# A change to a kernel

A Trainium2 kernel in raw Bass for eight cores. Each change is traced through the code before it is run; then its result is given, and at the end why.

## The inputs

From the reference program:

~~~python
D_MODEL = 1024
BATCH = 8
SEQ = 4096
DEPTH = 2
GRID_W = 64
CTX_LEN = 256
CHUNK = 128
A_HEADS = 4
A_HEAD_DIM = 128
A_W = A_HEADS * A_HEAD_DIM
B_GROUPS = 4
B_GROUP_DIM = 128
B_W = B_GROUPS * B_GROUP_DIM
AB_IN = 3 * A_W + 2 * B_W
AB_OUT = A_W + B_W
C_HEADS = 16
C_KV_HEADS = 4
C_GROUP = C_HEADS // C_KV_HEADS
C_HEAD_DIM = 64
C_Q_W = C_HEADS * C_HEAD_DIM
C_KV_W = C_KV_HEADS * C_HEAD_DIM
C_IN = 2 * C_Q_W + 2 * C_KV_W
WINDOW = 128
Q_BLOCK = 128
ROPE_BASE = 10000.0
NORM_EPS = 1e-6
NEG_INF = -1e30
N_EVEN = (DEPTH + 1) // 2
N_ODD = DEPTH // 2
def setup_inputs(seed: int = 0) -> dict:
    key = jax.random.key(seed)
    ks = jax.random.split(key, 16)
    def nrm(k, shape, s):
        return jax.random.normal(k, shape, jnp.float32) * s
    return {
        'x': nrm(ks[0], (BATCH, SEQ, D_MODEL), 1.0),
        'c': nrm(ks[1], (BATCH, D_MODEL), 1.0),
        'ctx': nrm(ks[2], (BATCH, CTX_LEN, D_MODEL), 1.0),
        'c_ctx': nrm(ks[3], (D_MODEL,), 1.0),
        'norm_g': 1.0 + nrm(ks[4], (DEPTH, D_MODEL), 0.02),
        'ada_w': nrm(ks[5], (DEPTH, D_MODEL, 3 * D_MODEL), 0.5 * D_MODEL ** -0.5),
        'ada_b': nrm(ks[6], (DEPTH, 3 * D_MODEL), 0.02),
        'w_in_ab': nrm(ks[7], (N_EVEN, D_MODEL, AB_IN), D_MODEL ** -0.5),
        'v_norm_g': 1.0 + nrm(ks[8], (N_EVEN, A_W), 0.02),
        'spatial_w': nrm(ks[9], (N_EVEN, A_HEADS, CHUNK, CHUNK), CHUNK ** -0.5),
        'spatial_b': 1.0 + nrm(ks[10], (N_EVEN, A_HEADS, CHUNK), 0.02),
        'w_out_ab': nrm(ks[11], (N_EVEN, AB_OUT, D_MODEL), AB_OUT ** -0.5),
        'w_in_c': nrm(ks[12], (N_ODD, D_MODEL, C_IN), D_MODEL ** -0.5),
        'sink_logit': nrm(ks[13], (N_ODD, C_HEADS), 0.5),
        'w_out_c': nrm(ks[14], (N_ODD, C_Q_W, D_MODEL), C_Q_W ** -0.5),
        'final_g': 1.0 + nrm(ks[15], (D_MODEL,), 0.02),
    }
~~~

## The kernel

This version passes the check below. Parts that the changes do not touch are left out, as marked.

~~~python
import numpy as np
import concourse.bass as bass
import concourse.mybir as mybir
from concourse.bass_utils import run_bass_kernel_spmd
F32 = mybir.dt.float32
BF16 = mybir.dt.bfloat16
AF = mybir.ActivationFunctionType
ALU = mybir.AluOpType
D = 1024
S = 4096
LC = 256
NT = S // 128
EPS = 1e-6
class Count:
# ... lines 15 to 26 left out
    def done(self, name, key):
        return self.step(name, key, 1)
    def landed(self, name, key, slot):
        return self.step(name + str(slot), key, 16)
    def at(self, name, key):
        where, value = self.known.get((name, key), (name, 1))
        return self.sem(where), value
# ... lines 34 to 39 left out
class Banks:
    def __init__(self, nc, known):
# ... lines 42 to 46 left out
        self.full = [nc.alloc_semaphore("full_%d" % i) for i in range(12)]
        self.free = [nc.alloc_semaphore("free_%d" % i) for i in range(12)]
        self.uses = [0] * 12
    def take(self, key, bank):
        n = self.uses[bank]
        self.uses[bank] = n + 1
        self.now[key] = (bank, n)
        return bank, n
    def of(self, key):
        return self.known.get(key, (0, 0))
    def filled(self, key):
        bank, n = self.of(key)
        return self.full[bank], n + 1
    def emptied(self, key):
        bank, n = self.of(key)
        return self.free[bank], n + 1
class Map:
    def __init__(self, nc, lo, size):
        self.nc, self.at, self.end = nc, lo, lo + size
    def t(self, name, shape, dt=F32):
        n = int(np.prod(shape[1:])) * (2 if dt == BF16 else 4)
        off = (self.at + 31) // 32 * 32
        assert off + n <= self.end, (name, off, n, self.end)
        self.at = off + n
        return self.nc.alloc_sbuf_tensor_at("s_" + name, list(shape), dt, offset=off)
    def sub(self, size):
        off = (self.at + 31) // 32 * 32
        assert off + size <= self.end, (off, size, self.end)
        self.at = off + size
        return Map(self.nc, off, size)
    def again(self):
        return Map(self.nc, self.at, self.end - self.at)
def ap(t, off, dims, p0=0, n=128):
    base = 0
    if type(t) is Bank:
        t, base = t.t, t.base
    row = int(np.prod(list(t.shape)[1:]))
    return bass.AP(t, p0 * row + base + off, [[row, n]] + [list(d) for d in dims])
PERM = np.array([p if p < 64 else 191 - p for p in range(128)])
def _tables():
    tb = {}
    tb["ident"] = np.eye(128, dtype=np.float32)
    r2 = np.arange(2)[:, None, None, None]
# ... lines 90 to 115 left out
    kk = np.arange(256)[None, :]
# ... lines 117 to 133 left out
def build(known):
    nc = bass.Bass("TRN2", target_bir_lowering=False)
    C = Count(nc, known[0])
    P = Banks(nc, known[1])
    def din(name, shape):
        return nc.dram_tensor(name, list(shape), F32, kind="ExternalInput")
# ... lines 140 to 150 left out
    d_xb = nc.dram_tensor("xb_scratch", [S, 512], BF16, kind="Internal")
    d_sgb = nc.dram_tensor("sgb_scratch", [128, 4, S], BF16, kind="Internal")
    d_yT = nc.dram_tensor("yT_scratch", [128, 8, S], BF16, kind="Internal")
    d_out = nc.dram_tensor("out", [S, D], F32, kind="ExternalOutput")
    lo = (nc.sbuf_base + 31) // 32 * 32
    M = Map(nc, lo, nc.sbuf_usable_end - lo)
    identF, identB, onesF = M.t("identF", [128, 128]), M.t("identB", [128, 128], BF16), M.t("onesF", [128, 128])
# ... lines 158 to 165 left out
    xd = [M.t("xd%d" % i, [128, D], BF16) for i in range(2)]
# ... lines 167 to 174 left out
    GT = [a.t("GT%d" % g, [128, 32, 128], BF16) for g in range(4)]
    syb = [a.t("syb0", [128, S], BF16)]
# ... lines 177 to 180 left out
    vhc = [a.t("vhc%d" % i, [128, 512], BF16) for i in range(2)]
# ... lines 182 to 194 left out
    winc = ek.again().t("winc", [128, 5, 8, 512], BF16)
# ... lines 196 to 198 left out
    st6 = [r.t("st6_%d" % i, [128, 12]) for i in range(2)]
    r0 = r.again()
    xt = [r.t("xt%d" % i, [128, D]) for i in range(4)]
    xn = [r.t("xn%d" % i, [128, D], BF16) for i in range(4)]
    stg = [r.t("stg%d" % i, [128, D]) for i in range(2)]
    r1 = r.again()
    hT = [r.t("hT%d" % i, [128, 8, 512], BF16) for i in range(2)]
    r2 = r.again()
# ... lines 207 to 210 left out
    ya = [r.t("ya%d" % i, [128, 512], BF16) for i in range(3)]
    sgo = [r.t("sgo%d" % i, [128, 512], BF16) for i in range(3)]
# ... lines 213 to 218 stand in the diff
    awst0 = [b.t("awst%d" % i, [128, 8, 256]) for i in range(4)]
    woutc = wo1
    b = r0.again()
    XR = [b.t("XR%d" % i, [128, 8, 512], BF16) for i in range(3)]
    XR.append(r1.again().t("XR3", [128, 8, 512], BF16))
    b = Map(nc, r1.at + 8192, p1_end - r1.at - 8192)
    TT = [b.t("TT%d" % i, [128, 32, 130], BF16) for i in range(2)]
    syb += [b.t("syb%d" % i, [128, S], BF16) for i in (1, 2)]
    b = r0.again()
# ... lines 228 to 237 stand in the diff
    ogT = [b.t("ogT%d" % i, [128, 8, 128], BF16) for i in range(2)]
    qr = [b.t("qr%d" % i, [128, D], BF16) for i in range(2)]
    on_t = [b.t("on0", [128, 256])]
    assert b.at <= r0.at
    b = wk.again()
    x1t = [b.t("x1t%d" % i, [128, D]) for i in range(6)]
    yTg = [b.t("yTg%d" % i, [128, 8, 256], BF16) for i in range(2)]
    t1 = [b.t("ra%d" % i, [128, 512]) for i in range(2)]
    t2 = [b.t("rb%d" % i, [128, 512]) for i in range(2)]
    b = Map(nc, r1.at, rk.end - r1.at)
# ... lines 248 to 280 stand in the diff
            extra += [("wt", k)] + ([("wlt", k + 2)] if k < 6 else [])
        extra += [("wcl", 0), ("wcl", 1)]
        for i in range(20):
            extra += [("wc", i)] + ([("wcl", i + 2)] if i < 18 else [])
        main = []
        for m in range(8):
            for j in range(4):
# ... lines 288 to 293 stand in the diff
            main.append(("mix", (m, 3)))
        first, rest = main[:24], main[24:]
        out = [("norm", t) for t in range(4)] + [("turn", (0, h)) for h in range(4)] + first
        done = 0
        for i, s_ in enumerate(rest):
            out.append(s_)
# ... lines 300 to 312 stand in the diff
    B_STEPS = (("QK", 0), ("QK", 1), ("PV", 0), ("QK", 2), ("PV", 1), ("QK", 3), ("PV", 2), ("PV", 3), ("ogT", 0),
               ("out", 0), ("fin", 0))
    def steps_3():
        at_a, at_b, out = {}, {}, []
        def a_next(t):
            i = at_a.get(t, 0)
            if 0 <= t < NT and i < len(A_STEPS):
                at_a[t] = i + 1
                out.append((A_STEPS[i], t))
# ... lines 322 to 337 left out
    S1, S2, SL = steps_1(), steps_2(), steps_3()
# ... lines 339 to 364 left out
    rope_n = {}
    for w, k in SL:
# ... lines 367 to 372 stand in the diff
        def take(key, banks=(0, 1, 2, 3, 4, 5), which=0):
            z, n = P.take(key, banks[ring[which] % len(banks)])
            ring[which] += 1
            return z, n
        def ada(l, cb):
            z, n = take(("ada", l, cb))
# ... lines 379 to 384 left out
            i.then_inc(P.full[z], 1)
        def modT_of(l, q, mod):
            z, n = take(("modT", l, q))
            e.wait_ge(*P.emptied(("ada", l, 7)))
# ... lines 389 to 392 left out
            i.then_inc(P.full[z], 1)
        def bcast(key, mod, p0, c0):
            z, n = take(key)
            e.wait_ge(*P.emptied(("ada", key[1], 11)))
            e.wait_ge(*C.at("ones", 0))
            e.wait_ge(P.free[z], n)
            e.matmul(out=P.f[z][:], lhsT=onesF[p0:p0 + 1, :], rhs=mod[p0:p0 + 1, c0:c0 + 512], start=True, stop=True
                     ).then_inc(P.full[z], 1)
# ... lines 401 to 415 left out
        def turn_pair(key, j_of, xs, ks, nt):
            z, n = take(key, (6, 7), 1)
            e.wait_ge(P.free[z], n)
            for i, k in enumerate(ks):
                for j, x_ in enumerate(xs):
                    o = i * nt + j * 128
                    last = e.transpose(out=P.b[z][:, o:o + 128], in_=x_[:, k * 128:(k + 1) * 128], identity=identB[:])
            last.then_inc(P.full[z], 1)
        e.wait_ge(*C.at("ident", 0))
        for cb in range(8):
# ... lines 426 to 435 left out
        for w, k in S1:
# ... lines 437 to 454 left out
            elif w in ("gb", "ga", "u"):
                m, c = k
                blk = {"gb": 4, "ga": 2, "u": 0}[w]
# ... lines 458 to 500 left out
            elif w == "cz":
# ... lines 502 to 508 left out
                i.then_inc(P.full[z], 1)
            elif w == "cf":
# ... lines 511 to 515 left out
                e.matmul(out=P.f[z][:, 0:256], lhsT=fc[:, 256:384], rhs=ZT[k][:, 256:512], start=False, stop=True
                         ).then_inc(P.full[z], 1)
            elif w == "co":
# ... lines 519 to 525 left out
                for kk in range(8):
                    i = e.matmul(out=P.f[z][:], lhsT=yTc[:, kk, j * 128:(j + 1) * 128], rhs=woutc[:, kk, cb * 512:(cb + 1) * 512],
                                 start=kk == 0, stop=kk == 7)
                i.then_inc(P.full[z], 1)
# ... lines 530 to 535 left out
        e.wait_ge(*C.at("tpad", 0))
        for w, (g, i) in S2:
# ... lines 538 to 543 stand in the diff
                        e.wait_ge(*P.emptied(("S1", g, jc)))
            else:
                e.wait_ge(*P.emptied(("M2", g, i)))
            e.wait_ge(P.free[z], n)
            if w == "S1":
                for jj in range(8):
                    for r2 in range(2):
                        r_ = slice(64 * r2, 64 * r2 + 64)
                        i_ = e.matmul(out=P.f[z][:, r2 * 512 + jj * 64:r2 * 512 + (jj + 1) * 64], lhsT=XR[i][r_, jj, g * 128:(g + 1) * 128],
                                      rhs=tab1[r_, i * 8 + jj, :], start=True, stop=True)
            elif w == "M2":
                for s in range(8):
                    i_ = e.matmul(out=P.f[z][:, s * 128:(s + 1) * 128], lhsT=GT[g][:, 8 * i + s, :], rhs=fc[:, 0:128], start=True, stop=True)
            else:
                for s in range(8):
# ... lines 559 to 563 left out
                    i_ = e.matmul(out=P.f[z][64:127, o:o + 128], lhsT=T_[:, sl, 2:65], rhs=tab2[:, t0 + 256:t0 + 384], start=False, stop=True)
            i_.then_inc(P.full[z], 1)
        for i in range(4):
# ... lines 567 to 597 stand in the diff
                    e.wait_ge(*C.at("yl", k))
                if k == 0:
                    e.wait_ge(*C.at("wsx", 7))
                for cb in range(2):
                    z, n = P.take(("op", k, cb), Z[n_z % 2])
                    n_z += 1
                    e.wait_ge(P.free[z], n)
                    for kk in range(8):
                        i = e.matmul(out=P.f[z][:], lhsT=yTg[k // 2 % 2][:, kk, k % 2 * 128:(k % 2 + 1) * 128],
                                     rhs=wout[:, kk, cb * 512:(cb + 1) * 512], start=kk == 0, stop=kk == 7)
                    i.then_inc(P.full[z], 1)
            elif w == "turn":
                z, n = P.take(("lhT", k), X[n_x % 2])
                n_x += 1
                e.wait_ge(*C.at("xnl", k))
# ... lines 613 to 615 left out
                i.then_inc(P.full[z], 1)
            elif w in ("q0", "q1", "kv", "g0", "g1"):
                if w == "q0":
                    e.wait_ge(*P.emptied(("lhT", k)))
                blk = {"q0": 0, "q1": 1, "kv": 2, "g0": 3, "g1": 4}[w]
# ... lines 621 to 625 left out
                i.then_inc(P.full[z], 1)
            elif w == "qk":
# ... lines 628 to 631 left out
                for h in range(16):
                    r0 = 64 * (h // 8)
                    i = e.transpose(out=P.b[z][r0:r0 + 64, (h % 8) * 128:(h % 8 + 1) * 128], in_=qr[k % 2][:, h * 64:(h + 1) * 64],
                                    identity=identB[:])
                i.then_inc(P.full[z], 1)
                z, n = P.take(("kT", k), X[n_x % 2])
# ... lines 638 to 640 left out
                for kh in range(4):
                    i = e.transpose(out=P.b[z][:, kh * 128:(kh + 1) * 128], in_=ap(krd[k % 2], kh * 128, [[1, 128]]), identity=identB[:])
                i.then_inc(P.full[z], 1)
            elif w == "QK":
                t, kh = k
                c4 = 4 * (kh % 2)
                if kh == 0:
                    e.wait_ge(*P.emptied(("qT", t)))
# ... lines 649 to 655 stand in the diff
                    e.wait_ge(P.free[z], n)
                    lhs = kcT[:, kh, idx, :] if kind == "c" else kTd[:, kh, idx, :]
                    e.matmul(out=P.f[z][:], lhsT=lhs, rhs=qT[t % 3][:, c4:c4 + 4, :], start=True, stop=True).then_inc(P.full[z], 1)
            elif w == "PV":
                t, kh = k
                bl = blocks(t)
                z, n = P.take(("pv", t, kh), 6)
# ... lines 663 to 676 left out
                i.then_inc(P.full[z], 1)
            elif w == "ogT":
# ... lines 679 to 685 left out
                i.then_inc(P.full[z], 1)
# ... lines 687 to 697 left out
    def act(e):
# ... lines 699 to 708 left out
        for w, k in S1:
# ... lines 710 to 735 left out
            elif w in ("gx", "gc"):
# ... lines 737 to 742 left out
                e.copy(out=dst[:, cb * 512:(cb + 1) * 512], in_=P.f[z][:]).then_inc(P.free[z], 1)
            elif w in ("cnorm", "cfin"):
# ... lines 745 to 751 left out
                e.activation(out=xd[k][:], in_=cxt[k][:], func=AF.Square, accum_out=ssc[k][:, 0:1]).then_inc(*C.done("sqc", (l, k)))
            elif w == "cxb":
                z, n = P.of((w, k))
                e.wait_ge(*P.filled((w, k)))
                e.copy(out=xbc[k][:], in_=P.f[z][:]).then_inc(P.free[z], 1)
            elif w == "cgb":
                silu((w, k), sgbc[k], 256)
            elif w == "cz":
                z, n = P.of((w, k))
                e.wait_ge(*P.filled((w, k)))
                e.copy(out=ZT[k][:], in_=P.f[z][:]).then_inc(P.free[z], 1)
        for w, (g, i) in S2:
            if w == "S1" and i < 3:
                z, n = P.of((w, g, i))
# ... lines 766 to 771 stand in the diff
                if g >= 2:
                    e.wait_ge(*P.filled(("S2", g - 2, i)))
                e.copy(out=ap(TT[g % 2], 8 * i * 130 + 2, [[130, 8], [1, 128]]), in_=ap(P.f[z], 0, [[128, 8], [1, 128]])
# ... lines 775 to 787 stand in the diff
                e.wait_ge(*P.filled(("kv", k)))
                if k >= 4:
                    e.wait_ge(*P.filled(("pv", k - 3, 3)))
                e.copy(out=ap(Vp, k % NR * 260, [[65, 4], [1, 64]]), in_=ap(P.f[z], 256, [[64, 4], [1, 64]])).then_inc(*C.done("V", k))
            elif w in ("g0", "g1"):
                gb = int(w[1])
                z, n = P.of((w, k))
# ... lines 795 to 799 left out
            elif w == "qk":
# ... lines 801 to 804 left out
                e.copy(out=ap(qT[k % 3], 0, [[1, 1024]]), in_=P.b[z][:]).then_inc(P.free[z], 1)
# ... lines 806 to 821 left out
    def dve(e):
# ... lines 823 to 830 left out
        def ada(l, cb, dst):
# ... lines 832 to 852 left out
        def turned(key, l, xc, dst, ks, nt):
            z, n = P.of(key)
            e.wait_ge(*C.at("mods", (l, xc)))
            e.wait_ge(*P.filled(key))
            for i, k in enumerate(ks):
                o = e.tensor_scalar(out=dst[:, k, 0:nt], in0=P.b[z][:, i * nt:(i + 1) * nt], scalar1=AB[l][:, xc, k:k + 1],
                                    scalar2=AB[l][:, xc, 8 + k:9 + k], op0=ALU.mult, op1=ALU.add)
            o.then_inc(P.free[z], 1)
        def stats(key, tag, s):
            z, n = P.of(key)
            e.wait_ge(*P.filled(key))
            e.bn_stats(out=s[:, 0:6], in_=P.f[z][:]).then_inc(*C.done("bn", tag))
            e.wait_ge(*C.at("bn", tag))
            e.bn_aggr(out=s[:, 6:8], in_=s[:, 0:6]).then_inc(*C.done("ba", tag))
        def centred(key, tag, s, dst):
            z, n = P.of(key)
            e.wait_ge(*C.at("ba", tag))
            e.wait_ge(*C.at("vrs", tag))
            e.tensor_scalar(out=dst[:], in0=P.f[z][:], scalar1=s[:, 6:7], scalar2=s[:, 9:10], op0=ALU.subtract, op1=ALU.mult
                            ).then_inc(P.free[z], 1)
        e.wait_ge(*C.at("ident", 0))
        e.tensor_copy(out=identB[:], in_=identF[:]).then_inc(*C.done("identB", 0))
        e.wait_ge(*C.at("sc", 0))
        scdup_of(0)
        for cb in range(8):
# ... lines 878 to 886 left out
        for w, k in S1:
# ... lines 888 to 957 left out
            elif w == "wo":
                e.wait_ge(*C.at("wsl", k))
                e.wait_ge(*P.emptied(("gc", 0, 1)))
                e.wait_ge(*C.at("tabs", "fc"))
                e.tensor_tensor(out=woutc[:, k, :], in0=stg[k % 2][:], in1=gc0[:], op=ALU.mult).then_inc(*C.done("woutc", k))
            elif w in ("cnorm", "cfin"):
                l = 0 if w == "cnorm" else 1
                e.wait_ge(*C.at("rstdc", (l, k)))
                e.tensor_scalar(out=xd[k][:], in0=cxt[k][:], scalar1=ssc[k][:, 3:4], scalar2=None, op0=ALU.mult
                                ).then_inc(*C.done("xnc", (l, k)))
# ... lines 968 to 975 stand in the diff
                e.wait_ge(*P.filled((w, k)))
                e.tensor_tensor(out=yTc[:, 4 + k, :], in0=P.f[z][:, 0:256], in1=sgbc[k][:], op=ALU.mult).then_inc(P.free[z], 1)
            elif w == "co":
                j, cb = k
                z, n = P.of((w,) + k)
# ... lines 981 to 983 left out
        for w, (g, i) in S2:
            if w == "S1" and i == 3:
                z, n = P.of((w, g, i))
# ... lines 987 to 992 stand in the diff
                if i == 0:
                    e.wait_ge(*C.at("sgl", g))
                e.wait_ge(*P.filled((w, g, i)))
                o = ap(s_, 8 * i, [[64, 64], [1, 8]])
                e.tensor_tensor(out=o, in0=ap(P.f[z], 0, [[1, 64], [128, 8]]), in1=o, op=ALU.mult)
                if i == 0:
                    o = ap(s_, 32, [[64, 64]])
                    e.tensor_tensor(out=o, in0=ap(P.f[z], 64, [[1, 64]]), in1=o, op=ALU.mult)
                f, ns = (1, 7) if i == 0 else (0, 8)
                o = ap(s_, 64 - 8 * i - f, [[64, 64], [-1, ns]])
                e.tensor_tensor(out=o, in0=ap(P.f[z], f * 128 + 64, [[1, 64], [128, ns]]), in1=o, op=ALU.mult).then_inc(P.free[z], 1)
        e.wait_ge(*C.at("consl", 4))
# ... lines 1005 to 1019 stand in the diff
        for w, k in SL:
            if w == "op":
                x_ = x1t[k % 6]
                e.wait_ge(*C.at("xl", ("r", k)))
                for cb in range(2):
                    z, n = P.of(("op", k, cb))
# ... lines 1026 to 1028 left out
            elif w == "norm":
# ... lines 1030 to 1032 left out
                e.scalar_tensor_tensor(out=junk[:], in0=x_[:], scalar=1.0, in1=x_[:], op0=ALU.mult, op1=ALU.mult,
# ... lines 1034 to 1037 left out
                e.scalar_tensor_tensor(out=xnl[k % 2][:], in0=x_[:], scalar=s[:, 3:4], in1=Arow1[:],
                                       op0=ALU.mult, op1=ALU.mult).then_inc(*C.done("xnl", k))
# ... lines 1040 to 1046 stand in the diff
                r = rope_n[w, k]
                nh = 4 if w == "kv" else 8
                z, n = P.of((w, k))
# ... lines 1050 to 1061 left out
            elif w in ("g0", "g1"):
                gb = int(w[1])
                z, n = P.of((w, k))
                s_ = sg1[k % 3][:, gb * 512:(gb + 1) * 512]
                e.wait_ge(*C.at("tanh", (gb, k)))
                e.scalar_tensor_tensor(out=s_, in0=s_, scalar=1.0, in1=P.f[z][:], op0=ALU.add, op1=ALU.mult).then_inc(P.free[z], 1)
            elif w == "qk":
                z, n = P.of(("kT", k))
                e.wait_ge(*P.filled(("kT", k)))
# ... lines 1071 to 1118 left out
    def pool(e):
# ... lines 1120 to 1125 left out
        def vrstd(tag, s):
            e.wait_ge(*C.at("ba", tag))
            e.tensor_scalar(out=s[:, 8:9], in0=s[:, 7:8], scalar1=EPS, scalar2=None, op0=ALU.add).then_inc(*C.done("vms", tag))
            e.wait_ge(*C.at("vms", tag))
            e.tensor_tensor(out=s[:, 9:10], in0=s[:, 8:9], in1=mhalf[:, 0:1], op=ALU.pow).then_inc(*C.done("vrs", tag))
# ... lines 1131 to 1133 left out
        for w, k in S1:
# ... lines 1135 to 1150 left out
                e.tensor_tensor(out=yTc[:, k, :], in0=svt[svt_of[w, k] % 2][:, 0:256], in1=usc[k % 2][:], op=ALU.mult
                                ).then_inc(*C.done("ym", (w, k)))
# ... lines 1153 to 1159 stand in the diff
                    e.tensor_copy(out=ap(tab1, 0, [[1, 2048]]), in_=ap(awst0[2], 0, [[1, 2048]])).then_inc(*C.done("tabs", k))
                elif k == "tabc":
# ... lines 1162 to 1165 left out
            elif w == "wo":
                e.wait_ge(*C.at("wsl", k))
                e.wait_ge(*P.emptied(("gx", 0, 1)))
                e.wait_ge(*P.filled(("ada", 0, 11)))
                e.tensor_tensor(out=wout[:, k, :], in0=stg[k % 2][:], in1=gx0[:], op=ALU.mult).then_inc(*C.done("wsx", k))
            elif w == "wt":
                e.wait_ge(*C.at("wsl", 8 + k))
                e.wait_ge(*P.emptied(("gx", 1, 1)))
                e.wait_ge(*P.filled(("co", 1, 1)))
                e.tensor_tensor(out=wo1[:, k, :], in0=stg[k % 2][:], in1=gx1[:], op=ALU.mult).then_inc(*C.done("wot", k))
            elif w == "wc":
# ... lines 1177 to 1183 stand in the diff
        e.wait_ge(*C.at("ym", ("mix", (7, 3))))
        for j in range(29, 32):
# ... lines 1186 to 1200 stand in the diff
            if w == "norm":
                rstd("rstd", ("l", k), ss[k % 4], "sqd")
            elif w in ("q0", "q1", "kv"):
                r = rope_n[w, k]
# ... lines 1205 to 1211 stand in the diff
                    last = ("qT", k - 2) if k >= 2 else None
                e.wait_ge(*P.emptied((w, k)))
                if last is not None:
                    e.wait_ge(*P.filled(last))
# ... lines 1216 to 1226 left out
            elif w == "PV":
                t, kh = k
                e.wait_ge(*P.emptied(("pv", t, kh)))
                if kh == 0:
                    e.wait_ge(*P.emptied(("g0", t)))
                    e.wait_ge(*P.emptied(("g1", t)))
# ... lines 1233 to 1238 left out
    def sp(e):
        def ada_load(l, cb, n):
            e.dma_start(out=ap(awst_[l][cb % n], 0, [[1, 2048]]), in_=d_ada_w.ap()[l, :, cb * 2048:(cb + 1) * 2048]
                        ).then_inc(*C.landed("aw", (l, cb), cb % n))
# ... lines 1243 to 1247 left out
        def win_load(i):
            blk, kh = WIN0[i]
# ... lines 1250 to 1258 left out
        e.dma_start(out=identF[:], in_=d_ident.ap()).then_inc(*C.landed("ident", 0, 0))
        for cb in range(4):
            ada_load(0, cb, 4)
        e.dma_start(out=ng[:], in_=d_ng.ap()).then_inc(*C.landed("consp", 0, 0))
        for t in range(4):
            x_load(t)
        e.dma_start(out=swf[:].rearrange("p (h q) -> p h q", h=4), in_=d_sw.ap().rearrange("h q p -> q h p")
                    ).then_inc(*C.landed("consp", 1, 0))
        e.dma_start(out=vgT[:], in_=d_vg.ap()).then_inc(*C.landed("consp", 2, 0))
        e.dma_start(out=sbB[:], in_=bass.AP(d_sb, 0, [[0, 128], [1, 512]])).then_inc(*C.landed("consp", 3, 0))
        for cb in range(4, 8):
            e.wait_ge(*P.filled(("ada", 0, cb - 4)))
# ... lines 1271 to 1273 left out
        for j in range(2):
            e.dma_start(out=cxt[j][:], in_=d_ctx.ap()[j * 128:(j + 1) * 128, :]).then_inc(*C.landed("cxl", j, j))
        for w, k in S1:
# ... lines 1277 to 1283 left out
            elif w == "xb":
                e.wait_ge(*P.emptied((w, k)))
                e.dma_start(out=d_xb.ap()[k * 128:(k + 1) * 128, :], in_=xbo[k % 3][:]).then_inc(*C.landed("stx", k, k % 3))
            elif w == "gb":
                i = 4 * k[0] + k[1]
                e.wait_ge(*P.emptied((w,) + k))
                e.dma_start(out=d_sgb.ap()[:, k[1], k[0] * 512:(k[0] + 1) * 512], in_=sgo[i % 3][:]).then_inc(*C.landed("sts", i, i % 3))
            elif w == "mix":
# ... lines 1292 to 1297 stand in the diff
                    e.dma_start(out=ap(awst0[2], 0, [[1, 2048]]), in_=d_tab1.ap()).then_inc(*C.landed("wl", k, 2))
                elif k == "tabc":
                    e.wait_ge(*C.at("wcasta", WIN0[8]))
                    e.dma_start(out=ap(awst0[0], 0, [[1, 1024]]), in_=d_tabc.ap()).then_inc(*C.landed("wl", k, 0))
                else:
                    e.wait_ge(*C.at("wcastd", WIN0[7]))
                    e.dma_start(out=ap(awst0[3], 0, [[1, 768]]), in_=d_tab2.ap()).then_inc(*C.landed("wl", "tabii", 3))
                    e.dma_start(out=ap(awst0[3], 768, [[1, 384]]), in_=d_fc.ap()).then_inc(*C.landed("wl", k, 3))
            elif w == "adal":
# ... lines 1307 to 1309 left out
                elif cb < 2:
                    e.wait_ge(*C.at("xnc", (1, 1)))
                else:
                    e.wait_ge(*P.filled(("ada", 1, cb - 2)))
                ada_load(l, cb, 4 if l == 0 else 2)
            elif w in ("wol", "wlt", "wcl"):
                i = k + {"wol": 0, "wlt": 8, "wcl": 16}[w]
                if 2 <= i < 10:
                    e.wait_ge(*C.at("wsx", i - 2))
                    e.wait_ge(*C.at("woutc", i - 2))
# ... lines 1320 to 1337 stand in the diff
        for c in range(4):
            e.wait_ge(*P.filled(("u", 7, c)))
        e.wait_ge(*P.emptied(("mix", 7, 3)))
        for g in range(3):
            e.dma_start(out=syb[g][:], in_=d_sgb.ap()[:, g, :]).then_inc(*C.landed("sgl", g, g))
        for jc in range(4):
            e.wait_ge(*P.filled(("S1", 3, jc)))
        e.wait_ge(*C.at("wca", 19))
        e.dma_start(out=cosT[:], in_=d_cos.ap()).then_inc(*C.landed("consl", 0, 0))
        e.dma_start(out=sinT[:], in_=d_sin.ap()).then_inc(*C.landed("consl", 1, 0))
        e.dma_start(out=maskf[:], in_=d_mask.ap()).then_inc(*C.landed("consl", 2, 0))
        e.dma_start(out=esink[:], in_=bass.AP(d_sink, 0, [[0, 128], [1, 16]])).then_inc(*C.landed("consl", 3, 0))
        e.dma_start(out=fg[:], in_=bass.AP(d_fg, 0, [[0, 128], [1, D]])).then_inc(*C.landed("consl", 4, 0))
# ... lines 1351 to 1361 stand in the diff
                    e.wait_ge(*C.at("stx", ("o", k - 6)))
                e.dma_start(out=x1t[k % 6][:], in_=d_x.ap()[k * 128:(k + 1) * 128, :]).then_inc(*C.landed("xl", ("r", k), k % 6))
# ... lines 1364 to 1369 stand in the diff
                e.wait_ge(*C.at("fin", t))
                e.dma_start(out=d_out.ap()[t * 128:(t + 1) * 128, :], in_=x1t[t % 6][:]).then_inc(*C.landed("stx", ("o", t), t % 6))
        for t in range(NT - 6, NT):
            e.wait_ge(*C.at("stx", ("o", t)))
# ... lines 1374 to 1384 left out
def host_inputs(inputs):
# ... lines 1386 to 1389 left out
    x, c, ctx, c_ctx = f(inputs["x"]), f(inputs["c"]), f(inputs["ctx"]), f(inputs["c_ctx"])
# ... lines 1391 to 1422 left out
~~~

## The check

Each version is built for the chip and then run in the instruction-level simulator with its race detector on. The run must end, and the outputs must be finite and agree with the reference within bounds. A version can fail by a data race, a semaphore race, a deadlock, NaN or inf, wrong values, a read of memory that it has not written, or a refusal by the build. The simulator fills memory that was never written with NaN and refuses most reads of bytes that still belong to an earlier tile.

## Change 1, to the kernel above

~~~diff
--- before.py
+++ after.py
@@ -213,6 +213,7 @@
     xbo = [r.t("xbo%d" % i, [128, 512], BF16) for i in range(3)]
     p1_end = r.at
     usc = [r.t("usc%d" % i, [128, 256]) for i in range(2)]
+    st6c = [r.t("st6c%d" % i, [128, 12]) for i in range(2)]
     b = r2.again()
     mod0, swf = b.t("mod0", [128, 2048]), b.t("swf", [128, 512])
     b = Map(nc, wo_at, 32768)
@@ -228,10 +229,11 @@
     cosT, sinT = b.t("cosT", [128, NT * 64]), b.t("sinT", [128, NT * 64])
     fg, esink, maskb = b.t("fg", [128, D]), b.t("esink", [128, 16]), b.t("maskb", [128, 256], BF16)
     maskf = b.again().t("maskf", [128, 256])
-    junk = b.t("junk", [128, D], BF16)
-    xnl = [b.t("xnl%d" % i, [128, D], BF16) for i in range(2)]
+    xnl = [b.t("xnl0", [128, D], BF16)]
+    b = Map(nc, r1.at - 8192, 8192)
+    hTd = b.again().t("hTd", [128, 8, 256], BF16)
     og = [b.t("og%d" % i, [128, D], BF16) for i in range(2)]
-    assert b.at <= r1.at
+    kcT, Vc = b.t("kcT", [128, 4, 2, 128], BF16), b.t("Vc", [128, 2, 4, 65], BF16)
     b = Map(nc, xd_at, 4096)
     krd = [b.t("krd%d" % i, [128, 4, 2, 64], BF16) for i in range(2)]
     b = rk.again()
@@ -248,33 +250,32 @@
     NR = 4
     PT = [b.t("PT%d" % i, [128, 512], BF16) for i in range(12)]
     kTd, Vp = b.t("kTd", [128, 4, NR, 128], BF16), b.t("Vp", [128, NR, 4, 65], BF16)
-    kcT, Vc = b.t("kcT", [128, 4, 2, 128], BF16), b.t("Vc", [128, 2, 4, 65], BF16)
+    xnl.append(b.t("xnl1", [128, D], BF16))
     qT = [b.t("qT%d" % i, [128, 8, 128], BF16) for i in range(3)]
     sg1 = [b.t("sgl%d" % i, [128, D]) for i in range(3)]
-    hTl_at = (b.at + 31) // 32 * 32
     hT1 = [b.t("hTl%d" % i, [128, 8, 128], BF16) for i in range(2)]
-    on_t.append(b.t("on1", [128, 256]))
     den = [b.t("den%d" % i, [128, 8]) for i in range(2)]
-    hTd = Map(nc, hTl_at, 4096).t("hTd", [128, 8, 256], BF16)
+    junk = b.t("junk", [128, D], BF16)
+    on_t.append(Map(nc, r1.at - 1024, 1024).t("on1", [128, 256]))
     awst_, scd_, adab_ = (awst0, awst1), (scdup0, scdup1), (adab0, adab1)
     def steps_1():
         extra = [("tabl", "tabc"), ("tabl", "tabi"), ("tabl", "fc")] + [("adal", (0, cb)) for cb in (9,)]
         extra += [("tab", "tabc"), ("adal", (0, 8)), ("tab", "tabi"), ("adal", (0, 10)), ("tab", "fc"), ("adal", (0, 11))]
-        for cb in (8, 9, 10, 11):
-            extra += [("ada", (0, cb))]
-        extra += [("gx", (0, 0)), ("gx", (0, 1)), ("gc", (0, 0)), ("gc", (0, 1)), ("wol", 0), ("wol", 1)]
         ctx = [("cnorm", 0), ("cnorm", 1), ("cturn", 0), ("cturn", 1), ("cxb", 0), ("cxb", 1), ("cv", 0), ("cv", 1)]
         ctx += [("cgb", g) for g in range(4)]
         for h in range(4):
             ctx += [("cga", h), ("cu", h), ("cmix", h), ("cz", h)]
         ctx += [("cf", g) for g in range(4)]
+        extra += ctx[:12] + [("ada", (0, cb)) for cb in (8, 9, 10, 11)]
+        extra += [("gx", (0, 0)), ("gx", (0, 1)), ("gc", (0, 0)), ("gc", (0, 1)), ("wol", 0), ("wol", 1)]
+        ctx = ctx[12:]
         for k in range(8):
-            extra += ctx[4 * k:4 * k + 2] + [("wo", k)] + ctx[4 * k + 2:4 * k + 4] + ([("wol", k + 2)] if k < 6 else [])
+            extra += ctx[3 * k:3 * k + 1] + [("wo", k)] + ctx[3 * k + 1:3 * k + 3] + ([("wol", k + 2)] if k < 6 else [])
         for j in range(2):
             extra += [("co", (j, 0)), ("co", (j, 1)), ("cfin", j)]
         extra += [("adal", (1, 0)), ("adal", (1, 1))]
         for cb in range(12):
-            extra += [("ada", (1, cb))] + ([("adal", (1, cb + 2))] if cb < 10 else [])
+            extra += [("ada", (1, cb)), ("", 0)] + ([("adal", (1, cb + 2)), ("", 0)] if cb < 10 else [])
         extra += [("wlt", 0), ("wlt", 1), ("modT", (1, 0)), ("modT", (1, 1)), ("modT", (1, 2)), ("modT", (1, 3))]
         extra += [("gx", (1, 0)), ("gx", (1, 1)), ("ar", (1, 0)), ("ar", (1, 1))]
         for k in range(8):
@@ -288,6 +289,8 @@
                 main += [("xb", 4 * m + j)] + ([("norm", 4 * m + 4 + j)] if m < 7 else [])
             for j in range(4):
                 main += [("v", 4 * m + j), ("gb", (m, j))]
+            if m == 7:
+                main += [("xrl", jc) for jc in range(4)]
             for h in range(4):
                 main += [("ga", (m, h)), ("u", (m, h))] + ([("turn", (m + 1, h))] if m < 7 else [])
                 main += [("mix", (m, h - 1))] if h else []
@@ -300,13 +303,14 @@
             upto = (i + 1) * len(extra) // (len(rest) - 12)
             out += extra[done:upto]
             done = max(done, upto)
-        return out + extra[done:]
+        return [s_ for s_ in out + extra[done:] if s_[0] != ""]
     def steps_2():
         out = [("S1", (0, i)) for i in range(4)]
         for g in range(5):
             for i in range(4):
                 out += ([("S2", (g - 1, i))] if g > 0 else []) + ([("M2", (g, i))] if g < 4 else [])
                 out += [("S1", (g + 1, i))] if g < 3 else []
+                out += [(("dturn", (i, 0)) if i < 2 else ("dkv", (i - 2, 0)))] if g == 1 else [("dkT", (i, 0))] if g == 2 and i < 2 else []
         return out
     ORDER = "lbAbbAbbpAbbAbAaobAnb"
     A_STEPS = ("load", "op", "norm", "turn", "q0", "q1", "kv", "g0", "g1", "qk")
@@ -367,6 +371,7 @@
         if w in ("q0", "q1", "kv"):
             rope_n[w, k] = len(rope_n)
     rope_at = {v: k for k, v in rope_n.items()}
+    WIN1 = [(blk, q) for blk in (2, 0, 1, 3, 4) for q in range(4)]
     WIN0 = [(blk, kh) for blk in (3, 1, 4, 2, 0) for kh in range(2)]
     def pe(e):
         ring = [0, 0, 0]
@@ -538,6 +543,33 @@
             z, n = take((w, g, i), (8, 9, 10, 11), 2)
             if w == "S1":
                 e.wait_ge(*C.at("xrl", i))
+            elif w == "dturn":
+                e.wait_ge(*C.at("xnc", (1, 1)))
+                e.wait_ge(P.free[z], n)
+                for c in range(4):
+                    for j in range(2):
+                        o = c * 256 + j * 128
+                        i_ = e.transpose(out=P.b[z][:, o:o + 128], in_=xd[j][:, (4 * g + c) * 128:(4 * g + c + 1) * 128], identity=identB[:])
+                i_.then_inc(P.full[z], 1)
+                continue
+            elif w == "dkv":
+                if g == 0:
+                    e.wait_ge(*P.emptied(("dturn", 0, 0)))
+                    e.wait_ge(*P.emptied(("dturn", 1, 0)))
+                    e.wait_ge(*C.at("wca", 3))
+                e.wait_ge(P.free[z], n)
+                for kk in range(8):
+                    i_ = e.matmul(out=P.f[z][:, 0:512], lhsT=hTd[:, kk, g * 128:(g + 1) * 128], rhs=winc[:, 2, kk, :],
+                                  start=kk == 0, stop=kk == 7)
+                i_.then_inc(P.full[z], 1)
+                continue
+            elif w == "dkT":
+                e.wait_ge(*C.at("kd", g))
+                e.wait_ge(P.free[z], n)
+                for kh in range(4):
+                    i_ = e.transpose(out=P.b[z][:, kh * 128:(kh + 1) * 128], in_=ap(krd[g], kh * 128, [[1, 128]]), identity=identB[:])
+                i_.then_inc(P.full[z], 1)
+                continue
             elif w == "M2":
                 if i == 0:
                     for jc in range(4):
@@ -567,31 +599,7 @@
             e.wait_ge(*P.emptied(("S2", 3, i)))
         Z, X, SC = (0, 1), (5, 7), (2, 3, 4)
         n_z = n_x = n_s = 0
-        for i in range(2):
-            z, n = P.take(("dturn", i), X[i])
-            e.wait_ge(*C.at("xnc", (1, 1)))
-            e.wait_ge(P.free[z], n)
-            for c in range(4):
-                for j in range(2):
-                    o = c * 256 + j * 128
-                    i_ = e.transpose(out=P.b[z][:, o:o + 128], in_=xd[j][:, (4 * i + c) * 128:(4 * i + c + 1) * 128], identity=identB[:])
-            i_.then_inc(P.full[z], 1)
-        for j in range(2):
-            z, n = P.take(("dkv", j), Z[j])
-            if j == 0:
-                e.wait_ge(*P.emptied(("dturn", 0)))
-                e.wait_ge(*P.emptied(("dturn", 1)))
-                e.wait_ge(*C.at("wca", 19))
-            e.wait_ge(P.free[z], n)
-            for kk in range(8):
-                i_ = e.matmul(out=P.f[z][:], lhsT=hTd[:, kk, j * 128:(j + 1) * 128], rhs=winc[:, 2, kk, :], start=kk == 0, stop=kk == 7)
-            i_.then_inc(P.full[z], 1)
-            z, n = P.take(("dkT", j), X[j])
-            e.wait_ge(*C.at("kd", j))
-            e.wait_ge(P.free[z], n)
-            for kh in range(4):
-                i_ = e.transpose(out=P.b[z][:, kh * 128:(kh + 1) * 128], in_=ap(krd[j], kh * 128, [[1, 128]]), identity=identB[:])
-            i_.then_inc(P.full[z], 1)
+        e.wait_ge(*C.at("wca", 19))
         for w, k in SL:
             if w == "op":
                 if k % 2 == 0:
@@ -649,7 +657,7 @@
                     e.wait_ge(*P.emptied(("kT", min(t + 1, NT - 1))))
                     if t == 0:
                         for j in range(2):
-                            e.wait_ge(*P.emptied(("dkT", j)))
+                            e.wait_ge(*P.emptied(("dkT", j, 0)))
                 for bi, (kind, idx, mk) in enumerate(blocks(t)):
                     z, n = P.take(("s", t, kh, bi), SC[n_s % 3])
                     n_s += 1
@@ -766,6 +774,14 @@
                 e.wait_ge(*P.filled((w, g, i)))
                 e.copy(out=ap(GT[g], 8 * i, [[32, 2], [64, 64], [1, 8]]), in_=ap(P.f[z], 0, [[512, 2], [1, 64], [64, 8]])
                        ).then_inc(P.free[z], 1)
+            elif w == "dkv":
+                z, n = P.of((w, g, i))
+                e.wait_ge(*C.at("kd", g))
+                e.copy(out=ap(Vc, g * 260, [[65, 4], [1, 64]]), in_=ap(P.f[z], 256, [[64, 4], [1, 64]])).then_inc(P.free[z], 1)
+            elif w == "dkT":
+                z, n = P.of((w, g, i))
+                e.wait_ge(*P.filled((w, g, i)))
+                e.copy(out=ap(kcT, g * 128, [[256, 4], [1, 128]]), in_=ap(P.b[z], 0, [[128, 4], [1, 128]])).then_inc(P.free[z], 1)
             elif w == "M2":
                 z, n = P.of((w, g, i))
                 e.wait_ge(*P.filled((w, g, i)))
@@ -775,13 +791,6 @@
                        ).then_inc(P.free[z], 1)
         e.wait_ge(*C.at("consl", 4))
         e.activation(out=esink[:], in_=esink[:], func=AF.Exp).then_inc(*C.done("esx", 0))
-        for j in range(2):
-            z, n = P.of(("dkv", j))
-            e.wait_ge(*C.at("kd", j))
-            e.copy(out=ap(Vc, j * 260, [[65, 4], [1, 64]]), in_=ap(P.f[z], 256, [[64, 4], [1, 64]])).then_inc(P.free[z], 1)
-            z, n = P.of(("dkT", j))
-            e.wait_ge(*P.filled(("dkT", j)))
-            e.copy(out=ap(kcT, j * 128, [[256, 4], [1, 128]]), in_=ap(P.b[z], 0, [[128, 4], [1, 128]])).then_inc(P.free[z], 1)
         for w, k in SL:
             if w == "kv":
                 z, n = P.of(("kv", k))
@@ -968,8 +977,8 @@
             elif w == "cturn":
                 turned((w, k), 0, 1, hTc, range(4 * k, 4 * k + 4), 256)
             elif w == "cv":
-                stats((w, k), (w, k), st6[k % 2])
-                centred((w, k), (w, k), st6[k % 2], vhc[k])
+                stats((w, k), (w, k), st6c[k])
+                centred((w, k), (w, k), st6c[k], vhc[k])
             elif w == "cf":
                 z, n = P.of((w, k))
                 e.wait_ge(*P.emptied(("cgb", k)))
@@ -987,6 +996,16 @@
                 e.wait_ge(*P.filled((w, g, i)))
                 e.tensor_copy(out=ap(GT[g], 8 * i, [[32, 2], [64, 64], [1, 8]]), in_=ap(P.f[z], 0, [[512, 2], [1, 64], [64, 8]])
                               ).then_inc(P.free[z], 1)
+            elif w == "dturn":
+                if g == 0:
+                    e.wait_ge(*C.at("wca", 19))
+                turned((w, g, i), 1, 1, hTd, range(4 * g, 4 * g + 4), 256)
+            elif w == "dkv":
+                z, n = P.of((w, g, i))
+                e.wait_ge(*P.filled((w, g, i)))
+                e.wait_ge(*C.at("kone", 0))
+                e.tensor_copy(out=ap(krd[g], 0, [[320, 2], [128, 2], [1, 64]]), in_=ap(P.f[z], 0, [[128, 2], [64, 2], [1, 64]])
+                              ).then_inc(*C.done("kd", g))
             elif w == "S2":
                 z, n = P.of((w, g, i))
                 s_ = syb[g % 3]
@@ -1005,15 +1024,7 @@
         e.tensor_copy(out=maskb[:], in_=maskf[:]).then_inc(*C.done("maskc", 0))
         e.wait_ge(*C.at("esx", 0))
         e.tensor_scalar(out=esink[:], in0=esink[:], scalar1=2.0, scalar2=None, op0=ALU.mult).then_inc(*C.done("sink", 0))
-        e.wait_ge(*C.at("syl", 3))
-        for i in range(2):
-            turned(("dturn", i), 1, 1, hTd, range(4 * i, 4 * i + 4), 256)
-        for j in range(2):
-            z, n = P.of(("dkv", j))
-            e.wait_ge(*P.filled(("dkv", j)))
-            e.wait_ge(*C.at("vone", 0))
-            e.tensor_copy(out=ap(krd[j], 0, [[320, 2], [128, 2], [1, 64]]), in_=ap(P.f[z], 0, [[128, 2], [64, 2], [1, 64]])
-                          ).then_inc(*C.done("kd", j))
+        e.wait_ge(*C.at("syl", 4))
         e.wait_ge(*P.emptied(("ar", 1, 1)))
         e.wait_ge(*C.at("sink", 0))
         e.wait_ge(*C.at("maskc", 0))
@@ -1040,7 +1051,7 @@
             elif w == "turn":
                 z, n = P.of(("lhT", k))
                 e.wait_ge(*P.filled(("lhT", k)))
-                e.wait_ge(*(P.filled(("g1", k - 2)) if k >= 2 else P.filled(("dkv", 1))))
+                e.wait_ge(*(P.filled(("g1", k - 2)) if k >= 2 else P.filled(("dkv", 1, 0))))
                 e.tensor_tensor(out=ap(hT1[k % 2], 0, [[128, 8], [1, 128]]), in0=ap(P.b[z], 0, [[128, 8], [1, 128]]),
                                 in1=ap(AB[1], 8, [[1, 8], [0, 128]]), op=ALU.add).then_inc(P.free[z], 1)
             elif w in ("q0", "q1", "kv"):
@@ -1153,7 +1164,7 @@
             elif w in ("cnorm", "cfin"):
                 rstd("rstdc", (0 if w == "cnorm" else 1, k), ssc[k], "sqc")
             elif w == "cv":
-                vrstd((w, k), st6[k % 2])
+                vrstd((w, k), st6c[k])
             elif w == "tab":
                 e.wait_ge(*C.at("wl", k))
                 if k == "tabi":
@@ -1177,7 +1188,8 @@
                 e.wait_ge(*C.at("wsl", 16 + k))
                 if k == 0:
                     e.wait_ge(*P.filled(("ar", 1, 1)))
-                e.tensor_copy(out=ap(winc, k * 1024, [[1, 1024]]), in_=stg[k % 2][:]).then_inc(*C.done("wca", k))
+                blk, q = WIN1[k]
+                e.tensor_copy(out=ap(winc, blk * 4096 + q * 1024, [[1, 1024]]), in_=stg[k % 2][:]).then_inc(*C.done("wca", k))
         e.wait_ge(*P.emptied(("mix", 7, 3)))
         e.wait_ge(*C.at("sts", 31))
         e.wait_ge(*C.at("stx", 31))
@@ -1186,15 +1198,15 @@
             e.wait_ge(*C.at("sty", j))
         e.memset(ap(TT[0], 0, [[130, 32], [1, 2]]), 0.0)
         e.memset(ap(TT[1], 0, [[130, 32], [1, 2]]), 0.0).then_inc(*C.done("tpad", 0))
-        for i in range(4):
-            e.wait_ge(*P.filled(("S2", 3, i)))
-        e.wait_ge(*C.at("syl", 3))
-        e.wait_ge(*P.filled(("dturn", 1)))
-        e.memset(Vp[:], 1.0)
+        e.wait_ge(*P.filled(("dturn", 1, 0)))
         e.memset(Vc[:], 1.0)
         for kk in krd:
             i = e.memset(kk[:], 0.0)
-        i.then_inc(*C.done("vone", 0))
+        i.then_inc(*C.done("kone", 0))
+        for i in range(4):
+            e.wait_ge(*P.filled(("S2", 3, i)))
+        e.wait_ge(*C.at("syl", 4))
+        e.memset(Vp[:], 1.0).then_inc(*C.done("vone", 0))
         e.wait_ge(*C.at("vone", 0))
         e.wait_ge(*C.at("maskc", 0))
         for w, k in SL:
@@ -1205,7 +1217,7 @@
                 if w == "kv":
                     dims = [[128, 2], [64, 2], [1, 64]]
                     o_ = ap(krd[k % 2], 0, [[320, 2], [128, 2], [1, 64]])
-                    last = ("kT", k - 2) if k >= 2 else ("dkT", k)
+                    last = ("kT", k - 2) if k >= 2 else ("dkT", k, 0)
                 else:
                     dims = [[64, 8], [1, 64]]
                     o_ = ap(qr[k % 2], int(w[1]) * 512, dims)
@@ -1292,6 +1304,16 @@
                 i = 4 * k[0] + k[1]
                 e.wait_ge(*C.at("ym", (w, k)))
                 e.dma_start(out=d_yT.ap()[:, k[1], k[0] * 512:(k[0] + 1) * 512], in_=ya[i % 3][:]).then_inc(*C.landed("sty", i, i % 3))
+            elif w == "xrl":
+                if k == 0:
+                    for j in range(29, 32):
+                        e.wait_ge(*C.at("stx", j))
+                    e.wait_ge(*P.filled(("turn", 7, 3)))
+                if k == 3:
+                    e.wait_ge(*P.filled(("u", 6, 3)))
+                for r2 in range(2):
+                    e.dma_start(out=ap(XR[k], 0, [[1, 4096]], 64 * r2, 64),
+                                in_=bass.AP(d_xb, (32 * r2 + 8 * k) * 512, [[64 * 512, 64], [1, 4096]])).then_inc(*C.landed("xrl", k, k))
             elif w == "tabl":
                 if k == "tabi":
                     e.wait_ge(*C.at("wcasta", WIN0[6]))
@@ -1320,18 +1342,10 @@
                 elif i >= 10:
                     e.wait_ge(*(C.at("wot", i - 10) if i < 18 else C.at("wca", i - 18)))
                 src = (d_wout0, d_wout1, d_win1)[("wol", "wlt", "wcl").index(w)]
-                e.dma_start(out=stg[i % 2][:], in_=src.ap()[:, k * 1024:(k + 1) * 1024]).then_inc(*C.landed("wsl", i, i % 2))
+                o = k * 1024 if w != "wcl" else WIN1[k][0] * 4096 + WIN1[k][1] * 1024
+                e.dma_start(out=stg[i % 2][:], in_=src.ap()[:, o:o + 1024]).then_inc(*C.landed("wsl", i, i % 2))
                 if w == "wlt" and k == 0:
                     e.dma_start(out=Arow1[:], in_=bass.AP(d_ngrow, D, [[0, 128], [1, D]])).then_inc(*C.landed("gbl", 0, 0))
-        for j in range(29, 32):
-            e.wait_ge(*C.at("stx", j))
-        e.wait_ge(*P.filled(("turn", 7, 3)))
-        for jc in range(4):
-            if jc == 3:
-                e.wait_ge(*P.filled(("u", 6, 3)))
-            for r2 in range(2):
-                e.dma_start(out=ap(XR[jc], 0, [[1, 4096]], 64 * r2, 64),
-                            in_=bass.AP(d_xb, (32 * r2 + 8 * jc) * 512, [[64 * 512, 64], [1, 4096]])).then_inc(*C.landed("xrl", jc, jc))
         for j in range(29, 32):
             e.wait_ge(*C.at("sts", j))
             e.wait_ge(*C.at("sty", j))
@@ -1351,11 +1365,16 @@
         for g in range(4):
             for i in range(4):
                 e.wait_ge(*P.emptied(("S2", g, i)))
+            if g == 3:
+                e.wait_ge(*C.at("syl", 2))
+                e.dma_start(out=d_yT.ap()[:, 7, 0:512], in_=syb[0][:, 0:512]).then_inc(*C.landed("syl", 4, 1))
+                e.dma_start(out=d_yT.ap()[:, 7, 512:], in_=syb[0][:, 512:]).then_inc(*C.landed("syl", 3, 0))
+                continue
             e.dma_start(out=d_yT.ap()[:, 4 + g, :], in_=syb[g % 3][:]).then_inc(*C.landed("syl", g, 0))
             if g == 0:
                 e.wait_ge(*C.at("syl", 0))
                 e.dma_start(out=syb[0][:], in_=d_sgb.ap()[:, 3, :]).then_inc(*C.landed("sgl", 3, 0))
-        e.wait_ge(*C.at("syl", 3))
+        e.wait_ge(*C.at("syl", 4))
         for w, k in SL:
             if w == "load":
                 if k >= 6:
@@ -1364,6 +1383,8 @@
                 if k % 2 == 0:
                     if k >= 4:
                         e.wait_ge(*P.filled(("op", k - 3, 1)))
+                    if k == 4:
+                        e.wait_ge(*C.at("syl", 3))
                     e.dma_start(out=yTg[k // 2 % 2][:], in_=d_yT.ap()[:, :, k * 128:(k + 2) * 128]).then_inc(*C.landed("yl", k, k // 2 % 2))
             elif w == "fin":
                 t = k[0]
~~~

### Trace

1. Hunks in order.
 - `st6c0/1` are added after `p1_end`.
 - The tail of the second-phase map changes: `xnl0` stays, and a new map of 8192 bytes at `r1.at - 8192` holds `hTd` (under `og0/og1`), `og`, `kcT` and `Vc`.
 - The `rk` map loses `kcT/Vc` and gains `xnl1` and `junk`; `on1` goes to `Map(nc, r1.at - 1024, 1024)`.
 - `steps_1`: context steps move earlier, `("", 0)` spacers are filtered out, and `xrl` becomes a step in m = 7.
 - `steps_2`: `dturn`, `dkv` and `dkT` steps on banks 8 to 11.
 - `WIN1` reorders the loads of `winc` (semaphores `wsl`, `wca`).
 - PE, ACT and DVE: the context K/V work moves into the S2 loop, with keys `(w, i, 0)`.
 - Pool: `kone` is split from `vone`.
 - SP: the last store of `yT` is split into `syl` 4 (slot 1) and `syl` 3 (slot 0), with a wait at load k = 4.

2. `st6c`. It grows the end of `r` by about 112 bytes past `p1_end`. `stats` and `centred` on DVE and `vrstd` on Pool all take `st6c[k]`, so the name is consistent. `bn` is waited before `bn_aggr`, and `vrs` before `centred`. Closed.

3. What lay at `r1.at - 8192`? `xt` (4 x 4096), `xn` (4 x 2048) and `stg` (2 x 4096) precede `r1 = r.again()`, so the 8192 bytes are exactly `stg0` and `stg1`. XR0 to XR2 take 24576 bytes, exactly `xt` plus `xn`, so they end where `stg0` begins. `cosT` 8192, `sinT` 8192, `fg` 4096, `esink` 64, `maskb` 512 and `xnl0` 2048 make 23104 of 24576 bytes. The removed assert hides no overrun here.

4. The new 8 KiB in bytes, with base B = `r1.at - 8192`. All tile sizes between `r0` and `r1` are multiples of 32, so B is aligned.
 - `hTd` comes from `b.again()`: 8 x 256 x 2 = 4096, at B+0 to 4096, and `b` does not advance.
 - `og0`: B+0 to 2048; `og1`: B+2048 to 4096.
 - `kcT`: 4 x 2 x 128 x 2 = 2048, at B+4096 to 6144.
 - `Vc`: 2 x 4 x 65 x 2 = 1040, at B+6144 to 7184.
 - `on1`: 256 x 4 = 1024, at `r1.at - 1024` = B+7168 to 8192.

 Does `on1` meet `Vc`? Yes: bytes 7168 to 7184 belong to both. The separate Map for `on1` asserts only against its own 1024 bytes, and the map of `Vc` only against 8192, so no build assert sees it.

5. Which elements of `Vc` are they? Bytes 1024 to 1040 of `Vc` are elements 512 to 519. Context block 1 begins at 260, and its head 3 at 260 + 195 = 455, so these are columns 57 to 64 of `Vc[:, 1, 3, :]`: seven value columns and the ones column 64. They coincide with the fp32 columns 0 to 3 of `on1`, on every partition.

6. Are both live together? `Vc` is written once, by Pool's memset and ACT's `dkv` copies, and is the context V of the attention loop for all t. `on_t` holds `on0` and `on1`, a [128, 256] fp32 buffer for one group's output (4 heads x 64). The lines that write it are left out. Two buffers for four groups per tile, with Pool's `PV` step waiting `P.emptied(("pv", t, kh))`, make `on1` in use during the loop. Nothing restores `Vc` afterwards.

7. Is it a data race? All `pv` use bank 6: `P.take(("pv", t, kh), 6)`. A result that reads bank 6 comes after `filled`, thus after that group's matmuls. Its engine then frees the bank, and Pool's wait on `emptied` fits this. The next PV on PE waits for that free, assuming the left-out lines keep the usual `P.free` wait. So the write of `on1` for (t, 1) lies after PV(t, 1) and before PV(t, 3); the next one lies after PV(t, 3) fills. Read and write are then ordered both ways, and the damage shows as values.

8. What values? Each fp32 word overlays two bf16 elements. The upper half reads as an ordinary value of the output; the lower half, at columns 57, 59, 61 and 63, is mantissa noise. Its eight exponent bits are all ones in about 1 of 256 cases, which is NaN. One write covers 4 x 128 = 512 such halves, about two NaN expected per write, with the remaining ones ranging to around 1e38. The matmul over 128 keys carries a NaN in any partition to the whole column of every query. Over 32 tiles and eight cores a NaN or inf is nearly certain. The ones column is also replaced, so the denominator of head group 3 is wrong as well.

9. `hTd` over `stg0`: DVE `dturn` waits `wca` 19 before writing; `og` is written only in the later loop. `Vc` memset over `stg1`: Pool is past its own `wca` 19 copies, and `filled(dturn, 1)` follows PE's wait on `tpad`, whose memset comes after those copies. Closed.

10. `kone` chain: PE `dturn` fills, Pool memsets `Vc` and `krd`, DVE `dkv` writes `krd` and signals `kd`, ACT copies V and frees, PE `dkT` waits `kd`. `krd` lies over `xd`, which `dturn` has finished reading at `filled(dturn, 1)`. The order has no cycle: PE's `dturn` needs `xnc` and its bank freed, DVE's also `wca` 19, and `wca` 19 needs nothing from S2.

11. `WIN1`: i = 0 to 3 fill block 2, quarters 0 to 3, at 8192 + q x 1024 elements, on both the DMA source and the `winc` destination. `wca` 3 therefore covers `winc[:, 2]`, and PE waits `wca` 19 before the loop. Closed.

12. `xrl`: k = 0 waits `stx` 29 to 31 and `turn (7, 3)`, closing `xn`; k = 3 waits `u (6, 3)`, closing `hT0`. These PE steps precede the `xrl` position and depend on no later SP load. Closed.

13. `syl`: slot 0 carries g = 0, 1, 2, and `syl` 2 is waited before the split stores; slot 1 carries `syl` 4. Loads k = 0 and 2 read columns 0 to 511 and follow `syl` 4; k = 4 waits `syl` 3. Whether anything overlays `syb0` before that store lands depends on maps left out.

14. Banks 8 to 11: the `P.b` form is defined in left-out lines, and no fault can be shown. `take((w, g, i))` agrees with `P.of((w, g, i))` and the waits on `("dkT", j, 0)`.

15. Weighing. The 16-byte overlap of `Vc` and `on1` is certain from printed sizes and is met at the first use of `on1` followed by a group-3 PV. Ordering by bank 6 makes a race less likely than corrupted data, and the mantissa halves read as bf16 make NaN or inf more likely than merely finite errors. The forecast is a non-finite result.

Verdict before the run: it produces NaN or inf (chance of passing: 4 in 100).

### Result

The version read memory that it had not written, or went out of bounds.

~~~text
RuntimeError: Attempt to read data for sbuf tensor s_Vc_174 (id: 137) accessed memory that's potentially conflicting with
  - s_on1_220 (line 71, 
~~~

## Trying a fix

Step 4 found this fault: the message's s_Vc_174, id 137, and s_on1_220 are the two tiles sharing bytes 7168 to 7184. The first map's 1472 free bytes above xnl0 hold the 1024 of on1, so both tiles fit without moving Vc.

~~~diff
--- before.py
+++ after.py
@@ -231,4 +231,6 @@
     maskf = b.again().t("maskf", [128, 256])
     xnl = [b.t("xnl0", [128, D], BF16)]
+    on1 = b.t("on1", [128, 256])
+    assert b.at <= r1.at - 8192
     b = Map(nc, r1.at - 8192, 8192)
     hTd = b.again().t("hTd", [128, 8, 256], BF16)
@@ -257,5 +259,5 @@
     den = [b.t("den%d" % i, [128, 8]) for i in range(2)]
     junk = b.t("junk", [128, D], BF16)
-    on_t.append(Map(nc, r1.at - 1024, 1024).t("on1", [128, 256]))
+    on_t.append(on1)
     awst_, scd_, adab_ = (awst0, awst1), (scdup0, scdup1), (adab0, adab1)
     def steps_1():
~~~

The new on1 ends 24128 bytes into the area, below the 24576 where hTd and og begin, and the added assert guards that edge. XR2 held those bytes, but its matmuls finish before any attention result exists. No semaphore changes. The remaining risk is a second fault hidden by the refused read, chiefly the late wait for syl 3 if some left-out map places a loop tile over syb0. Chance of passing: 82 in 100.

The patched version passed the check.

The pass confirms that moving `on1` ends the refusal, and that the late wait for `syl` 3 raised no second fault; the patched version was not run on a chip. The patch cures the overlap, adds no wait, and keeps every other part of the change. The new assert changes no layout. The map at `xd_at` also has room for `on1`: the `krd` tiles take 2048 of its 4096 bytes.

## Why change 1 failed

The deciding rule is in `class Map`: each map asserts only against its own end, so two maps laid over one region are never compared, and the build accepts the layout. Before the change `kcT`, `Vc` and `on1` all came from one map that advances past each tile, with `qT`, `sg1` and `hT1` between `Vc` and `on1`. On a chip the two tiles would share bytes in the same way (not run).

The trace in hindsight. The fault was found in the trace; the predicted manifestation was wrong. Step 4 decided it, and its sums hold.

Step 7 is false at "the damage shows as values": the simulator refuses the read of `Vc` first, in line with the stated check, which refuses most reads of bytes that still belong to an earlier tile. Step 15 is false at "The forecast is a non-finite result": the run stopped on the conflicting read before any output was judged.

Steps 6 and 7 rested on left-out lines for the writer of `on1` and the PV waits, and step 8's estimate assumed those writes. The failing run did not settle the doubts of steps 13 and 14. The patched version leaves those lines unchanged and passed, so the check found no fault there.

To carry over. When a change places a tile by a fixed offset from the end of a region that another map fills from the start, add both in bytes, because each map's assert checks only its own end. Where two live tiles overlap and one is read after the other has written the shared bytes, this simulator refuses most such reads, so a refused read is likelier than a bad value.
